# A change to a kernel

A Trainium2 kernel in raw Bass. Each change is traced through the code before it is run; then its result is given, and at the end why.

## The inputs

From the reference program:

~~~python
D_MODEL = 1024
BATCH = 1
SEQ = 256
DEPTH = 2
GRID_W = 64
CTX_LEN = 256
CHUNK = 64
SHORT_CONV = 3
GLA_HEADS = 4
GLA_DK = 128
GLA_DV = 256
GLA_GATE_RANK = 16
GLA_GATE_TAU = 16.0
SSD_HEADS = 16
SSD_HEADDIM = 64
SSD_STATE = 128
SSD_GROUPS = 2
DT_MIN = 0.001
DT_MAX = 0.1
CONF_CH = D_MODEL
CONF_KERNEL = 31
GDN_HEADS = 8
GDN_DK = 128
GDN_DV = 128
N_EXPERTS = 16
EC_CAPACITY = 2
EXPERT_FF = D_MODEL
GLA_QK = GLA_HEADS * GLA_DK
GLA_V = GLA_HEADS * GLA_DV
SSD_INNER = SSD_HEADS * SSD_HEADDIM
SSD_BC = SSD_GROUPS * SSD_STATE
GDN_QK = GDN_HEADS * GDN_DK
GDN_V = GDN_HEADS * GDN_DV
AB_SPLITS = (GLA_QK, GLA_QK, GLA_V, GLA_V, 2 * GLA_GATE_RANK, SSD_INNER, SSD_INNER, SSD_BC, SSD_BC, 2 * SSD_HEADS)
IN_AB = 2 * GLA_QK + 2 * GLA_V + 2 * GLA_GATE_RANK + 2 * SSD_INNER + 2 * SSD_BC + 2 * SSD_HEADS
AB_MIX = GLA_V + SSD_INNER
CD_SPLITS = (CONF_CH, CONF_CH, GDN_QK, GDN_QK, GDN_V, GDN_V, 2 * GDN_HEADS, 2 * GDN_HEADS)
CD_MIX = CONF_CH + GDN_V
~~~

The reference program's inputs, by name, type and shape:

~~~text
x: float32 [1, 256, 1024]
c: float32 [1, 1024]
ctx: float32 [1, 256, 1024]
c_ctx: float32 [1024]
mod_w: float32 [2, 1024, 6144]
mod_b: float32 [2, 6144]
norm1_g: float32 [2, 1024]
norm2_g: float32 [2, 1024]
ab_w_in: float32 [1, 1024, 5696]
ab_b_in: float32 [1, 5696]
ab_w_out: float32 [1, 2048, 1024]
ab_b_out: float32 [1, 1024]
gla_w_gate2: float32 [1, 2, 16, 512]
gla_b_gate2: float32 [1, 2, 512]
gla_norm_g: float32 [1, 1024]
ssd_conv_w: float32 [1, 3, 1536]
ssd_conv_b: float32 [1, 1536]
ssd_dt_bias: float32 [1, 2, 16]
ssd_a_log: float32 [1, 2, 16]
ssd_d: float32 [1, 16]
ssd_norm_g: float32 [1, 1024]
cd_w_in: float32 [1, 1024, 6176]
cd_b_in: float32 [1, 6176]
cd_w_out: float32 [1, 2048, 1024]
cd_b_out: float32 [1, 1024]
conf_dw_w: float32 [1, 31, 1024]
conf_dw_b: float32 [1, 1024]
conf_ln_g: float32 [1, 1024]
conf_ln_b: float32 [1, 1024]
gdn_conv_w: float32 [1, 3, 3072]
gdn_a_log: float32 [1, 2, 8]
gdn_dt_bias: float32 [1, 2, 8]
gdn_norm_g: float32 [1, 1024]
moe_router: float32 [2, 1024, 16]
moe_w1: float32 [2, 16, 1024, 1024]
moe_w3: float32 [2, 16, 1024, 1024]
moe_w2: float32 [2, 16, 1024, 1024]
final_norm_g: float32 [1024]
~~~

## The kernel

This version passes the check below. Parts that the changes do not touch are left out, as marked.

~~~python
from contextlib import ExitStack
import concourse.bass as bass
from concourse import mybir
ALU = mybir.AluOpType
ACT = mybir.ActivationFunctionType
F32 = mybir.dt.float32
I32 = mybir.dt.int32
BF16 = mybir.dt.bfloat16
AX = mybir.AxisListType
P = 128
D = 1024
KD = D // P
SEQ = 256
T = 2 * SEQ
NT = T // P
# ... lines 16 to 22 left out
E, CAP = 16, 32
# ... lines 24 to 43 left out
CD_HALVES = {9: (1, 0), 18: (1, 1), 28: (2, 0), 32: (2, 1)}
# ... lines 45 to 70 left out
    def mod(layer, r):
        return [(f"mod{layer}{r}", i, 1) for i in range(2)]
# ... lines 73 to 80 left out
    halves = mod(1, 1) + mod(1, 2)
# ... lines 82 to 86 left out
NORM_ACT = 6
# ... lines 88 to 91 left out
        self.groups = weight_groups()
# ... lines 93 to 100 left out
def hybrid_backbone(nc, A, out):
    rg = Ring()
    assert tuple(rg.place[rg.first[f"moe{layer}"]] % RING for layer in range(2)) == MOE_SLOT
    with ExitStack() as ctx:
        def sem(name):
            return ctx.enter_context(nc.semaphore(name))
        def sb(name, shape, dt=F32, stack=ctx):
            return stack.enter_context(nc.sbuf_tensor(name, shape, dt))
        bank01 = ctx.enter_context(nc.psum_tensor("bank01", [P, 2, 512], F32))
        bank23 = ctx.enter_context(nc.psum_tensor("bank23", [P, 2, 512], F32))
        ps = [bank01[:, 0, :], bank01[:, 1, :], bank23[:, 0, :], bank23[:, 1, :]] \
# ... lines 112 to 114 left out
        hT = sb("hT", [P, KD, T])
        cols = sb("cols", [P, NCOLS])
        modT = sb("modT", [P, 2, 12, 4, 2])
        afac = sb("afac", [P, 2, 2, KD, 2])
        ident = sb("ident", [P, P])
        ones = sb("ones", [P, P])
        m_far = sb("m_far", [P, 2, P], BF16)
        identb = sb("identb", [P, P], BF16)
        rst64 = sb("rst64", [P, T])
        rst128 = sb("rst128", [P, T])
        small = sb("small", [P, T])
        rstd = sb("rstd", [P, T])
        iota1 = sb("iota1", [P, CAP])
        gbias = sb("gbias", [P, KD, 2])
        act_c = sb("act_c", [P, KD, 32])
# ... lines 130 to 135 stand in the diff
            return modT[:, layer, 2 * part + k // 4, k % 4, s:s + 1]
        with ExitStack() as st:
# ... lines 138 to 160 left out
            with ExitStack() as s2:
# ... lines 162 to 168 left out
                s_in = sb("s_in", [P, 3, T], F32, s2)
                row1 = sb("row1", [P, T], F32, s2)
# ... lines 171 to 176 stand in the diff
                dskI = hT[:, 0:4, :].rearrange("p a (b c) -> p (a b) c", c=P)
                wv = [mrow[:, :], rstd[:, :]]
# ... lines 179 to 181 left out
        with ExitStack() as st:
            xgs = sb("xgs", [P, 2, 2, KD, P], F32, st)
            htok = sb("htok", [P, NT, D], F32, st)
# ... lines 185 to 189 left out
            router = rst64[:, 0:KD * 32].rearrange("p (k e) -> p k e", e=32)
            aff = sb("aff", [P, NT, E], F32, st)
            affc = sb("affc", [P, 2, 48], F32, st)
# ... lines 193 to 195 left out
            lgT = pgate[:, 0, 0, 0:P]
# ... lines 197 to 199 left out
            xg = [[xgs[:, b, s, :, :] for s in range(2)] for b in range(2)]
            yex = [pgate[:, s, :, :].rearrange("p a b -> p (a b)") for s in range(2)]
            sil = [small[:, :], mrow[:, :]]
        with ExitStack() as st:
# ... lines 204 to 215 left out
            pmask = sb("pmask", [P, 5, 64], F32, st)
# ... lines 217 to 222 stand in the diff
            cacc2 = wk[:, 3:5, :]
            gsig = [rstd[:, 256 * i:256 * i + 256] for i in range(2)]
# ... lines 225 to 251 left out
        w_used = sem("w_used")
# ... lines 253 to 257 left out
        S = {}
        def sg(name):
            if name not in S:
                S[name] = sem(name)
            return S[name]
# ... lines 263 to 268 left out
        def ring_quarters(layer, gi, q, n=1):
            at = ring_place(layer, gi, q) % (4 * RING)
            return ring[:, :, :, :].rearrange("p a b n -> p (a b) n")[:, at:at + n, :].rearrange("p b n -> p (b n)")
        def load_experts(sp, first, layer):
# ... lines 273 to 281 left out
            def free(gi, q):
                g, k = order[order.index((gi, q)) - 4 * RING]
                if k == 3:
                    sp.wait_ge(w_used, first + g + 1)
                else:
                    sp.wait_ge(sg("quarter_used"), 36 * Q * layer + 3 * g + k + 1)
            if layer == 0:
                sp.wait_ge(sg("ssd_y"), 8)
                sp.dma_start(early[:, :], part(last, 0, 4096)).then_inc(early_in, 16)
                sp.wait_ge(sg("prod_done"), out_product(2, 7))
                half_of(0, 0)
                sp.wait_ge(w_used, first - RING + 1)
                half_of(0, 2)
# ... lines 295 to 301 stand in the diff
                whole(0)
# ... lines 303 to 308 left out
                sp.dma_start(hT[:, :, 0:SEQ], part(RING, 0, 2048).rearrange("p (k t) -> p k t", t=SEQ)).then_inc(spare_in, 16)
# ... lines 310 to 313 left out
                sp.wait_ge(w_used, first + 2 - RING + 1)
                half_of(2, 2)
                sp.wait_ge(sg("x_ready"), 3)
# ... lines 317 to 323 stand in the diff
            for gi in range(RING, 12 * Q):
# ... lines 325 to 366 left out
        PLAN = {"gla": plan("gla", AB_GLA, GLA_KINDS, "ab_b", 0), "ssd": plan("ssd", AB_SSD, SSD_KINDS, "ab_b", len(AB_GLA)),
                "cd": plan("cd", CD_ALL, CD_KINDS, "cd_b", 0)}
        PAIRS = [PLAN["gla"][j:j + 2] for j in range(1, 17, 2)] + [PLAN["ssd"][j:j + 2] for j in range(0, 20, 2)]
# ... lines 370 to 386 left out
        def mixed(u, n):
            return (0 if u < GLA_PAIRS else 12) + 4 * u + n
# ... lines 389 to 392 left out
        def out_product(v, n):
            return 7 * len(PAIRS) + OUT_ORDER.index((v, n)) + 1
# ... lines 395 to 398 left out
        def out_part(v, n):
            if n in (1, 5):
                return (small if n == 1 else sqb)[:, SEQ * (v % 2):SEQ * (v % 2) + SEQ]
# ... lines 402 to 408 stand in the diff
        mixed_out = {1: [bmc[:, i, SEQ * j:SEQ * j + SEQ] for i in range(2) for j in range(2)]
# ... lines 410 to 415 left out
        def out_weights(c):
            return slot(rg.first["about"] + c // 4)[:, c % 4, :].rearrange("p (k c) -> p k c", k=16)
# ... lines 418 to 445 left out
        def norm_tokens(cw, g):
            n = cw // 4
# ... lines 448 to 456 stand in the diff
            return 16 * layer + 2 * len(streams) * q + b
        @block.sync
        def _(sp):
# ... lines 460 to 469 left out
            for half in range(2):
                sp.wait_ge(sg("out_ready"), half + 1)
                sp.dma_start(out.rearrange("(k p) t -> p k t", p=P)[:, 4 * half:4 * half + 4, :],
                             hT[:, 4 * half:4 * half + 4, SEQ:T]).then_inc(sg("out_written"), 16)
            sp.wait_ge(sg("out_written"), 32)
        @block.tensor
        def _(pe):
            mm = nc.tensor.matmul
            def group_in(n):
                pe.wait_ge(landed[n % RING], rg.landed[n])
# ... lines 480 to 486 stand in the diff
                    pe.wait_ge(sg("mod_row_copied"), 3 * layer + r)
                for kh in halves:
                    if layer == 0 and r == 0 and kh == 1:
                        keep_warm(14, 0)
                    n = rg.at[f"mod{layer}{r}", kh]
                    group_in(n)
                    w = slot(n).rearrange("p g (k n) -> p g k n", k=4)
                    for k in range(4):
                        for g in range(4):
# ... lines 496 to 510 stand in the diff
                    nc.tensor.transpose(ps[7][:, q * P:(q + 1) * P], mrow[:, q * P:(q + 1) * P], ident[:, :])
                pe.drain().then_inc(sg("mod_turned"), 1)
            def modulation(layer, r):
                modulation_rows(layer, r)
                modulation_turn(layer, r)
            def cd_between(j):
                if j == 24:
                    gdn_gates()
                if j in CD_HALVES:
                    r, kh = CD_HALVES[j]
# ... lines 521 to 525 left out
            def norm(cw):
                for j in range(KD):
                    k = j // 2 + (KD // 2 if j % 2 else 0)
                    pe.wait_ge(sg("norm_squares2" if j % 2 else "norm_squared"), j // 2 + 1)
                    for g in range(4):
                        last = mm(ps[7][32 * g:32 * g + 32, 0:cw // 4], ones[:, 0:32], hT[:, k, norm_tokens(cw, g)],
                                  start=(j == 0), stop=(j == KD - 1), tile_position=(0, 32 * g))
                last.then_inc(sg("norm_sums"), 1)
            def norm_spread(i, cw):
                n = cw // 4
                pe.wait_ge(sg("norm_inverse"), i + 1)
                for g in range(4):
                    last = mm(norm_bank(i)[:, n * g:n * g + n], ident[:, 32 * g:32 * g + 1].broadcast_to([P, P]), rstd[:, 0:n],
                              start=True, stop=True, skip_group_check=True)
                last.then_inc(sg("norm_spread"), 1)
            def norm_sum(i, k, cw):
                pe.wait_ge(sg("norm_squared"), KD // 2 + 8 * (i - 1) + k + 1)
                for g in range(4):
                    last = mm(norm_bank(i)[32 * g:32 * g + 32, 0:cw // 4], ones[:, 0:32], hT[:, k, norm_tokens(cw, g)],
# ... lines 545 to 550 stand in the diff
# ... lines 551 to 555 left out
            def pair(u, hook):
                a, b = PAIRS[u]
                wa, wb = weights(a), weights(b)
# ... lines 559 to 639 left out
                def turns(u, n):
                    if u > GLA_PAIRS and n:
                        p = PAIRS[u - 1][n - 1]
                        if p["turn"] is not None:
                            turn(p)
# ... lines 645 to 1030 left out
            def out_projection_cd():
# ... lines 1032 to 1056 left out
                for c in range(4):
# ... lines 1058 to 1068 stand in the diff
                                                    5: (1, 1, 0, mixed_out[1], True),
# ... lines 1070 to 1106 left out
                    last.then_inc(sg("prod_done"), 1)
                for v, n in OUT_ORDER:
                    product(v, n)
                    if (v, n) == (0, 1):
                        pe.wait_ge(sg("ssd_squares"), 8)
# ... lines 1112 to 1162 stand in the diff
                    if q >= Q or b >= 2 * len(streams):
# ... lines 1164 to 1169 stand in the diff
                        pe.wait_ge(sg("moe_added"), 8 * (Q * layer + q - 1))
# ... lines 1171 to 1241 left out
                def turn_gates(u):
                    if u >= 2 * len(streams):
                        return
                    s, half = streams[u // 2], u % 2
# ... lines 1246 to 1248 left out
                    for r in range(2):
                        for tt in range(2):
                            last = nc.tensor.transpose(ps[5 + half][:, 256 * r + P * tt:256 * r + P * tt + P],
# ... lines 1252 to 1262 stand in the diff
                    if n:
# ... lines 1264 to 1271 left out
                    pe.wait_ge(sg("moe_xg"), gathered(layer, streams, q + 1, 0))
# ... lines 1273 to 1325 left out
            ssd_gates()
# ... lines 1327 to 1334 stand in the diff
            keep_warm(3, 5)
            project(PLAN["cd"], ready=2, between=cd_between)
            pe.wait_ge(sg("turn_copied"), counts["turn"])
# ... lines 1338 to 1344 stand in the diff
        @block.scalar
        def _(act):
# ... lines 1347 to 1349 left out
            def modulation(layer, r):
                act.wait_ge(sg("mod_rows"), 3 * layer + r + 1)
                if 3 * layer + r:
                    act.wait_ge(sg("mod_turned"), 3 * layer + r)
                act.drain()
                A_(mrow[:, :], ps[6][:, :], ACT.Copy).then_inc(sg("mod_row_copied"), 1)
            def norm(i, layer, which, cw):
                if i == 0:
                    act.wait_ge(consts_in, 48)
                    for k in range(KD // 2):
# ... lines 1360 to 1374 stand in the diff
                        cc = slice(s * SEQ, (s + 1) * SEQ)
                        last = A_(hT[:, k, cc], hT[:, k, cc], ACT.Identity, bias=mod(layer, 3 * which, k, s),
                                  scale=afac[:, layer, which, k, s:s + 1])
                    last.then_inc(sg("h_ready"), 1)
# ... lines 1379 to 1620 left out
            def out_projection_ab():
                for v, n in COPIES:
# ... lines 1623 to 1625 left out
                    A_(out_part(v, n), out_banks(v)[{1: 0, 5: 1, 6: 0, 4: 3}[n]], ACT.Copy).then_inc(sg("out_copied"), 1)
            def out_projection(layer, streams):
                act.wait_ge(sg("out_bias"), 1)
                for c in range(8):
# ... lines 1630 to 1632 left out
                    for s in streams:
# ... lines 1634 to 1656 stand in the diff
# ... lines 1657 to 1666 left out
                def result(q, hd):
                    act.wait_ge(w_used, used(layer, q, 10 + hd))
                    if layer + q:
                        act.wait_ge(sg("moe_sum"), 8 * (Q * layer + q))
                    for s in streams:
# ... lines 1672 to 1677 stand in the diff
# ... lines 1678 to 1781 left out
            act.dma_start(vbias[:, :, :].rearrange("p e c -> p (e c)"), A["gla_bv"].broadcast_to([P, 8 * P])).then_inc(consts_in, 16)
# ... lines 1783 to 1785 left out
            act.dma_start(router[:, :, :], A["router"][0]).then_inc(sg("router_in"), 16)
# ... lines 1787 to 1790 left out
# ... lines 1791 to 1799 stand in the diff
            project(PLAN["cd"], dest, lambda p: 0.0, between=gate_softplus)
            act.wait_ge(sg("glu_done"), KD)
            act.dma_start(router[:, :, :], A["router"][1]).then_inc(sg("router_in"), 16)
# ... lines 1803 to 1810 stand in the diff
        def _(dve):
            V = nc.vector
            def modulation(layer, r):
                dve.wait_ge(sg("mod_turned"), 3 * layer + r + 1)
                src = ps[7][:, :].rearrange("p (q g s) -> p g q s", q=4, g=4)[:, :, :, 0:2]
                bias = col(f"mod_b{layer}", 16 * r, 16).rearrange("p (g q) -> p g q", g=4).unsqueeze(3).broadcast_to([P, 4, 4, 2])
                V.tensor_tensor(modT[:, layer, 4 * r:4 * r + 4, :, :], src, bias, ALU.add)
                dve.drain().then_inc(sg("mod_added"), 1)
                if r != 1:
                    w = r // 2
                    sc = modT[:, layer, 6 * w + 2:6 * w + 4, :, :].rearrange("p a b s -> p (a b) s")
                    g = col("norm1" if w == 0 else "norm2", 8 * layer, 8).unsqueeze(2).broadcast_to([P, KD, 2])
                    V.scalar_tensor_tensor(afac[:, layer, w, :, :], sc, 1.0, g, ALU.add, ALU.mult).then_inc(sg("afac_ready"), 1)
            def squares(cw):
                for k in range(KD // 2, KD):
                    xk = x[:, k, T - cw:T]
                    V.tensor_tensor(hT[:, k, T - cw:T], xk, xk, ALU.mult).then_inc(sg("norm_squares2"), 1)
            def inverse_root(i, cw):
                n = cw // 4
                dve.wait_ge(sg("norm_sums"), i + 1)
# ... lines 1831 to 1837 stand in the diff
                    squares(cw)
                inverse_root(i, cw)
                for k in range(KD):
                    V.tensor_tensor(hT[:, k, c0:T], x[:, k, c0:T], norm_bank(i)[:, 0:cw], ALU.mult).then_inc(sg("norm_scaled"), 1)
                if i == 0:
                    return
                layer, which = i // 2, i % 2
                dve.wait_ge(sg("afac_ready"), 2 * layer + which + 1)
                dve.drain()
                for k in range(NORM_ACT, KD):
                    for s in range(c0 // SEQ, 2):
                        cc = slice(s * SEQ, (s + 1) * SEQ)
                        last = V.tensor_scalar(hT[:, k, cc], hT[:, k, cc], afac[:, layer, which, k, s:s + 1], mod(layer, 3 * which, k, s), ALU.mult, ALU.add)
                    last.then_inc(sg("h_shifted"), 1)
# ... lines 1852 to 1901 left out
                V.scalar_tensor_tensor(to, pair_banks(u)[bank], p["bias"], src, ALU.add, ALU.add).then_inc(sg("pair_out"), 1)
# ... lines 1903 to 2045 left out
            def gdn():
# ... lines 2047 to 2188 left out
                for g in range(4):
                    og2 = q_t[:, 2 * g:2 * g + 2, :, :]
                    V.tensor_tensor(og2, og2, onr[:, 2 * g:2 * g + 2, :].unsqueeze(3).broadcast_to([P, 2, 2, P]), ALU.mult).then_inc(sg("head_normed"), 1)
# ... lines 2192 to 2197 left out
            def final():
                inverse_root(4, SEQ)
                for k in range(KD):
# ... lines 2201 to 2206 stand in the diff
                lat, ctx_ = slice(SEQ, T), slice(0, SEQ)
                dve.drain()
                dve.wait_ge(sg("weights_mixed"), out_mixed(0, 0))
# ... lines 2210 to 2221 left out
                for v in range(4):
                    for n, (half, s, bank, product, copy) in enumerate(((0, 0, 2, 2, 1), (0, 1, 1, 3, 6), (1, 1, 0, 7, 5), (1, 0, 0, 7, 4))):
                        c, cc = 2 * v + half, slice(SEQ * s, SEQ * s + SEQ)
# ... lines 2225 to 2230 stand in the diff
                        dve.drain()
                        last = V.tensor_tensor(hT[:, c, cc], x[:, c, cc], x[:, c, cc], ALU.mult)
# ... lines 2233 to 2235 left out
            def out_projection(layer, streams, bias):
                for s in streams:
                    for h in range(2):
                        last = V.tensor_tensor(gbias[:, 4 * h:4 * h + 4, s], modT[:, layer, 4 + h, :, s], col(bias, 4 * h, 4), ALU.mult)
                last.then_inc(sg("out_bias"), 1)
# ... lines 2241 to 2246 stand in the diff
                dve.drain().then_inc(sg("x_ready"), 1)
            def route(layer, streams):
                n = 2 * len(streams)
                tl = slice(NT - n, NT)
# ... lines 2251 to 2258 stand in the diff
                V.tensor_reduce(rowst[:, 0, tl], lg, AX.X, ALU.max)
                dve.drain()
                V.tensor_tensor(aff[:, tl, :], lg, over_experts(rowst[:, 0, tl]), ALU.subtract).then_inc(sg("logits_shifted"), 1)
                dve.wait_ge(sg("aff_exp"), layer + 1)
# ... lines 2263 to 2267 left out
                dve.drain()
# ... lines 2269 to 2276 stand in the diff
                bufs = [affT, pickw[:, 0, :], pickw[:, 1, :], pickw[:, 0, :], pickw[:, 1, :]]
# ... lines 2278 to 2287 left out
                dve.drain().then_inc(sg("affinities"), 1)
                dve.wait_ge(sg("aff_turned"), 2 * layer + 2)
                V.tensor_copy(slotT[:, :, :], ps[4][:, 0:96].rearrange("p (a b) -> p a b", a=2))
                dve.drain()
                for e0, ne in ((0, 4), (4, E - 4)):
                    for s in streams:
                        for tt in range(2):
                            pv = pick[:, s, tt, CAP * e0:CAP * (e0 + ne)].rearrange("p (e c) -> p e c", e=ne)
# ... lines 2296 to 2301 stand in the diff
                                        aff[:, 2 * s + tt, :].unsqueeze(2).broadcast_to([P, E, CAP]), ALU.mult)
                dve.drain().then_inc(sg("picks"), 1)
                for i, s in enumerate(streams):
                    for half in range(2):
                        dve.wait_ge(sg("gates_turned"), 4 * layer + 2 * i + half + 1)
                        V.tensor_copy(gateT[:, s, 2 * half:2 * half + 2, :], ps[5 + half][:, :].rearrange("p (q t) -> p q t", q=2)).then_inc(sg("gates_copied"), 1)
                dve.drain().then_inc(sg("routed"), 1)
            def experts(layer, streams):
                def hidden(q, hf):
                    dve.wait_ge(w_used, used(layer, q, 4 * hf + 3))
# ... lines 2312 to 2500 left out
            project_ssd(dest, ssd_taps)
# ... lines 2502 to 2508 stand in the diff
            dve.wait_ge(sg("cd_consts"), 1)
            project(PLAN["cd"], dest, cd_taps, between=gate_softplus)
# ... lines 2511 to 2517 stand in the diff
        @block.gpsimd
        def _(pool):
# ... lines 2520 to 2546 left out
            def mix_weights(u):
                wa, wb = [weights(p) for p in PAIRS[u]]
                a11, a12, a21, a22 = wa[:, 0:4, :], wa[:, 4:8, :], wb[:, 0:4, :], wb[:, 4:8, :]
                pool.wait_ge(sg("prod_done"), 7 * u + 1)
                G.tensor_tensor(a11, a11, a21, ALU.subtract).then_inc(sg("weights_mixed"), 1)
                pool.drain()
                G.tensor_tensor(a21, a21, a22, ALU.add).then_inc(sg("weights_mixed"), 1)
                pool.wait_ge(sg("prod_done"), 7 * u + 3)
                pool.drain()
                G.tensor_tensor(a22, a22, a11, ALU.subtract).then_inc(sg("weights_mixed"), 1)
                pool.drain()
                G.tensor_tensor(a12, a12, a22, ALU.subtract).then_inc(sg("weights_mixed"), 1)
            def mix_h():
# ... lines 2560 to 2562 left out
                for to, a, b in ((t1, [hT[:, k, l] for k in range(4)], [hT[:, k, c] for k in range(4)]),
                                 (t2, [hT[:, 4 + k, l] for k in range(4)], t1), (t4, [hT[:, 4 + k, c] for k in range(4)], t2),
                                 (t3, [hT[:, 4 + k, l] for k in range(4)], [hT[:, k, l] for k in range(4)])):
# ... lines 2566 to 2576 stand in the diff
# ... lines 2577 to 2581 left out
                    elif n == 2:
                        pool.wait_ge(sg("prod_done"), out_product(v, 1))
# ... lines 2584 to 2600 left out
                        G.tensor_tensor(v, v, vbias[:, e, :], ALU.add).then_inc(sg("weights_mixed"), 1)
# ... lines 2602 to 2664 left out
            def gdn():
# ... lines 2666 to 2670 left out
# ... lines 2671 to 2676 stand in the diff
# ... lines 2677 to 2802 left out
    for gi, (name, half, kh) in enumerate(MOE_ORDER):
# ... lines 2804 to 2824 left out
        "router": np.tile(a["moe_router"].reshape(2, KD, P, E).transpose(0, 2, 1, 3), 2),
# ... lines 2826 to 2841 left out
~~~

## The check

Each version is built for the chip and then run in the instruction-level simulator with its race detector on. The run must end, and the outputs must be finite and agree with the reference within bounds. A version can fail by a data race, a semaphore race, a deadlock, NaN or inf, wrong values, a read of memory that it has not written, or a refusal by the build. The simulator fills memory that was never written with NaN and refuses most reads of bytes that still belong to an earlier tile.

## Change 1, to the kernel above

~~~diff
--- before.py
+++ after.py
@@ -130,6 +130,8 @@
         mrow = sb("mrow", [P, 512])
         dsk = sb("dsk", [P, SH])
         table = sb("table", [P, 1])
+        bcol = sb("bcol", [P, 1])
+        rtok = sb("rtok", [P, NT])
         def col(name, i=0, n=1):
             return cols[:, COL_AT[name] + i:COL_AT[name] + i + n]
         def mod(layer, part, k, s):
@@ -171,6 +173,7 @@
                 sqb = sb("sqb", [P, T], F32, s2)
                 dtT, acT, dtw, cdec, eal, albuf, nacT = [sb(f"ssd_g{i}", [P, NT, 64], F32, s2) for i in range(7)]
                 alog_e = sb("alog_e", [P, 1], F32, s2)
+                shift0 = sb("shift0", [P, P], F32, s2)
                 dtc, ac, sp_w, sp_l, sp_z, sp_u = [x[:, i, :] for i in range(6)]
                 cbs = [x[:, 6, :], x[:, 7, :]]
                 mats = [x[:, i, :] for i in (0, 2, 3, 4, 5)] + [row1[:, :], hT[:, 6, :], hT[:, 7, :]]
@@ -217,6 +220,7 @@
             emask = sb("emask", [P, 2, P], F32, st)
             trim = sb("trim", [P, 2, 64], F32, st)
             id64 = sb("id64", [P, 64], F32, st)
+            bdiag = [shift0[:, :], emask[:, 0, :]]
             conf = x[:, :, 0:SEQ]
             wkf = wk[:, :, :].rearrange("p a b -> p (a b)")
             cpad2 = wkf[:, 0:4 * (SEQ + 2)].rearrange("p (a b c) -> p a b c", a=2, b=2)
@@ -295,7 +299,7 @@
                 sp.dma_start(xgs[:, 1, :, :, :].rearrange("p s k c -> p (s k c)"), part(RING, 4096, 2048)).then_inc(spare_in, 16)
                 whole(1)
                 whole(2)
-                sp.wait_ge(sg("htok_turned"), 2 * NT)
+                sp.wait_ge(sg("norm_sums"), 2)
                 sp.dma_start(hT[:, :, :].rearrange("p k t -> p (k t)"), part(RING, 0, 4096)).then_inc(spare_in, 16)
             else:
                 sp.wait_ge(sg("gdn_O"), KD)
@@ -317,7 +321,7 @@
                 sp.dma_start(xgs[:, 1, 0, :, :].rearrange("p k c -> p (k c)"), part(RING, 7168, 1024)).then_inc(spare_in, 16)
                 sp.dma_start(htok[:, 0:2, :].rearrange("p t n -> p (t n)"), part(RING + 1, 0, 2048)).then_inc(spare_in, 16)
                 sp.dma_start(x[:, :, 0:SEQ], part(RING + 1, 2048, 2048).rearrange("p (k t) -> p k t", t=SEQ)).then_inc(spare_in, 16)
-                sp.wait_ge(sg("htok_turned"), 3 * NT)
+                sp.wait_ge(sg("norm_sums"), 4)
                 sp.dma_start(hT[:, :, SEQ:T], part(RING, 2048, 2048).rearrange("p (k t) -> p k t", t=SEQ)).then_inc(spare_in, 16)
                 sp.wait_ge(sg("logits_turned"), 2)
                 sp.dma_start(pgate[:, 0, :, :].rearrange("p a c -> p (a c)"), part(RING + 1, 4096, 1024)).then_inc(spare_in, 16)
@@ -402,7 +406,7 @@
             return nacT[:, :, :].rearrange("p t r -> p (t r)") if n == 4 else mrow[:, 0:SEQ]
         COPIES = [(0, 1), (0, 5), (1, 1), (1, 5)] + [(v, n) for v in range(2) for n in (6, 4)] \
             + [(v, n) for v in (2, 3) for n in (1, 5, 6, 4)]
-        OUT_MIX = [(0, 1), (1, 1), (0, 0), (0, 2), (1, 2), (0, 4), (0, 3), (1, 4), (1, 3), (2, 1), (2, 2), (2, 4), (2, 3),
+        OUT_MIX = [(0, 1), (1, 1), (0, 0), (0, 2), (1, 2), (0, 4), (0, 3), (1, 4), (1, 3), (2, 1), (2, 2), (2, 4), (2, 3), (4, 1), (4, 0),
                    (3, 1), (3, 2), (3, 4), (3, 3)]
         def out_mixed(v, n):
             return mixed(len(PAIRS), 0) + OUT_MIX.index((v, n)) + 1
@@ -448,9 +452,17 @@
             return slice(T - cw + n * g, T - cw + n * g + n)
         def h_wait(eng, i, k):
             if i and k >= NORM_ACT:
-                eng.wait_ge(sg("h_shifted"), (KD - NORM_ACT) * (i - 1) + k - NORM_ACT + 1)
+                eng.wait_ge(sg("h_shifted"), k - NORM_ACT + 1)
             else:
-                eng.wait_ge(sg("h_ready"), (KD + NORM_ACT * (i - 1) if i else 0) + k + 1)
+                eng.wait_ge(sg("h_ready"), (KD if i else 0) + k + 1)
+        def folded(s):
+            return rst64[:, 256 * s:256 * s + 256].rearrange("p (k e) -> p k e", e=32)
+        def router_folded(layer):
+            return mixed(len(PAIRS), 0) + len(OUT_MIX) + 1 if layer else out_mixed(4, 0)
+        def turns(layer):
+            return [(half, t) for half in range(2) for t in range(2 * layer, NT)]
+        def turn_bank(layer, m):
+            return ps[1 + m % 2 + (m >= 6)]
         def out_scaled_at(layer, c):
             return (k_t[:, c % 2, :, :].rearrange("p t c -> p (t c)") if layer else s_in[:, c % 2, :])
         def gathered(layer, streams, q, b):
@@ -480,7 +492,7 @@
             def keep_warm(n, bank):
                 for _ in range(n):
                     mm(ps[bank][:, 0:P], ident[:, :], ident[:, :], start=True, stop=True, skip_group_check=True)
-            def modulation_rows(layer, r, halves=(0, 1)):
+            def modulation_rows(layer, r, halves=(0, 1), between=None):
                 if layer == 0 and r == 0:
                     pe.wait_ge(sg("cond_ready"), 1)
                 else:
@@ -496,15 +508,20 @@
                             last = mm(ps[6][32 * g:32 * g + 32, :], act_c[:, 4 * kh + k, :], w[:, g, k, :],
                                       start=(kh == 0 and k == 0), stop=(kh == 1 and k == 3),
                                       tile_position=(0, 32 * g))
-                        if kh == 0 and r == 0 and k == 1 + 2 * (1 - layer):
+                        if k == 3:
+                            last.then_inc(w_used, 1)
+                        if kh == 0 and r == 0 and layer == 0 and k == 3:
                             norm_spread(layer, T)
-                    last.then_inc(w_used, 1)
+                        if between is not None:
+                            between(kh, k)
                 if halves[-1] == 1:
                     pe.drain().then_inc(sg("mod_rows"), 1)
             def modulation_turn(layer, r):
                 pe.wait_ge(sg("mod_row_copied"), 3 * layer + r + 1)
-                if r == 0:
-                    pe.wait_ge(sg("norm_scaled"), KD * (layer + 1))
+                if r == 0 and layer == 0:
+                    pe.wait_ge(sg("norm_scaled"), KD)
+                elif r == 0:
+                    pe.wait_ge(sg("norm_ms"), 2)
                 if layer or r:
                     pe.wait_ge(sg("mod_added"), 3 * layer + r)
                 for q in range(4):
@@ -545,6 +562,46 @@
                               start=(k == 0), stop=(k == KD - 1), tile_position=(0, 32 * g))
                 if k == KD - 1:
                     last.then_inc(sg("norm_sums"), 1)
+            def logit_shift(layer):
+                pe.wait_ge(sg("router_in"), 16 * (layer + 1))
+                for k in range(KD):
+                    for g in range(4):
+                        mm(ps[4][32 * g:32 * g + 32, 0:2], router[:, k, :], modT[:, layer, 6 + k // 4, k % 4, :],
+                           start=(k == 0), stop=(k == KD - 1), tile_position=(0, 32 * g))
+            def logit(layer, k):
+                if k == 0:
+                    pe.wait_ge(sg("weights_mixed"), router_folded(layer))
+                n = 64 if layer else P
+                for g in range(4):
+                    last = mm(ps[4][32 * g:32 * g + 32, 0:n], folded(1 if layer else g // 2)[:, k, :],
+                              x[:, k, norm_tokens(SEQ if layer else T, g)], start=(k == 0), stop=(k == KD - 1), tile_position=(0, 32 * g))
+                if k == KD - 1:
+                    last.then_inc(sg("logits"), 1)
+            def turn_logits(layer):
+                def groups(v, h):
+                    return v.rearrange("p (t h r) -> p t h r", h=2, r=32)[:, :, h, :]
+                def halves(bank, left, right, start, stop):
+                    for h in range(2):
+                        last = mm(bank[64 * h:64 * h + 64, 64:128].rearrange("p (t r) -> p t r", r=32), left, groups(right, h),
+                                  start=start, stop=stop, skip_group_check=True, tile_position=(0, 64 * h))
+                    return last
+                if layer:
+                    halves(ps[3], ones[:, 0:64], bdiag[1], True, False)
+                    pe.wait_ge(sg("logits_copied"), 2)
+                    halves(ps[3], lgT[:, 0:64], ident, False, True).then_inc(sg("logits_turned"), 1)
+                    halves(ps[0], rstd[:, 0:64], ident, True, True)
+                else:
+                    mm(ps[3][:, 0:P], ones[:, :], bdiag[0], start=True, stop=False)
+                    pe.wait_ge(sg("logits_copied"), 1)
+                    mm(ps[3][:, 0:P], lgT, ident[:, :], start=False, stop=True).then_inc(sg("logits_turned"), 1)
+                    mm(ps[0][:, 0:P], rstd[:, 0:P], ident[:, :], start=True, stop=True)
+            def turn_tokens(layer, m):
+                half, t = turns(layer)[m]
+                if m >= 2:
+                    pe.wait_ge(sg("htok_copied"), 8 * layer + min(m - 1 + m // 6, 6))
+                for k in range(4):
+                    last = nc.tensor.transpose(turn_bank(layer, m)[:, k * P:(k + 1) * P], x[:, 4 * half + k, t * P:(t + 1) * P], ident[:, :])
+                last.then_inc(sg("htok_turned"), 1)
             def gla_gate(n):
                 h, d = n // 2, n % 2
                 if n == 0:
@@ -1058,11 +1115,16 @@
                     chunk(c, 8)
                 for c in range(4, 8):
                     chunk(c, 0)
+                    if c == 4:
+                        logit_shift(1)
                     if c == 7:
                         for k in range(7):
                             norm_sum(3, k, SEQ)
+                        for k in range(7):
+                            logit(1, k)
                     chunk(c, 8)
                 norm_sum(3, 7, SEQ)
+                logit(1, 7)
             def out_projection_ab():
                 def product(v, n):
                     bank, half, k0, right, start = {1: (0, 0, 0, [mixA[:, k, 0:SEQ] for k in range(8)], True),
@@ -1112,51 +1174,46 @@
                         mm(ps[4], ones[:, :], squared[3], start=False, stop=True).then_inc(sg("ssd_sums"), 1)
                     if n == 7 and v % 2:
                         pe.drain().then_inc(w_used, 1)
+                    if (v, n) == (1, 7):
+                        logit_shift(0)
                     if (v, n) == (3, 4):
                         for k in range(6):
                             norm_sum(1, k, T)
+                        for k in range(6):
+                            logit(0, k)
                 for k in (6, 7):
                     norm_sum(1, k, T)
-            def route(layer, streams):
-                tiles = [t for t in range(NT) if t // 2 in streams]
-                def turn_tokens(i, t):
-                    for half in range(2):
-                        m = 2 * i + half + 8 * layer
-                        if i >= 1:
-                            pe.wait_ge(sg("htok_copied"), m - 1)
-                        for k in range(4):
-                            last = nc.tensor.transpose(ps[1 + half][:, k * P:(k + 1) * P],
-                                                       hT[:, 4 * half + k, t * P:(t + 1) * P], ident[:, :])
-                        last.then_inc(sg("htok_turned"), 1)
+                    logit(0, k)
+            def route(layer):
+                def turn_affinities():
+                    pe.wait_ge(sg("affinities"), 2 * layer + 1)
+                    for tt in range(2):
+                        last = nc.tensor.transpose(ps[3][0:48, tt * P:(tt + 1) * P], affc[:, tt, :], ident[:, :])
+                    last.then_inc(sg("aff_turned"), 1)
+                def between(kh, k):
+                    if (kh, k) == (0, 1):
+                        turn_logits(0)
+                    if (kh, k) == (0, 3):
+                        turn_affinities()
                 if layer:
                     keep_warm(7, 5)
-                    norm_spread(3, SEQ)
-                    keep_warm(3, 5)
-                pe.wait_ge(sg("router_in"), 16 * (layer + 1))
-                for k in range(KD):
-                    h_wait(pe, 2 * layer + 1, k)
-                    for t in tiles:
-                        last = mm(ps[0][32 * t:32 * t + 32, 0:P], router[:, k, :], hT[:, k, t * P:t * P + P],
-                                  start=(k == 0), stop=(k == KD - 1), tile_position=(0, 32 * t))
-                last.then_inc(sg("logits"), 1)
-                turn_tokens(0, tiles[0])
-                pe.wait_ge(sg("logits_copied"), layer + 1)
-                nc.tensor.transpose(ps[3][:, 0:P], lgT, ident[:, :]).then_inc(sg("logits_turned"), 1)
-                if layer == 0:
-                    modulation_turn(1, 0)
-                for i, t in enumerate(tiles):
-                    if i:
-                        turn_tokens(i, t)
-                keep_warm(6 if layer else 2, 5)
-                pe.wait_ge(sg("affinities"), 2 * layer + 1)
-                for tt in range(2):
-                    last = nc.tensor.transpose(ps[3][0:48, tt * P:(tt + 1) * P], affc[:, tt, :], ident[:, :])
-                last.then_inc(sg("aff_turned"), 1)
-                keep_warm(26, 5)
+                    turn_logits(1)
+                    keep_warm(8, 5)
+                    turn_affinities()
+                else:
+                    modulation_rows(1, 0, between=between)
+                for m in range(4):
+                    turn_tokens(layer, m)
+                if layer:
+                    keep_warm(14, 5)
                 pe.wait_ge(sg("affinities"), 2 * layer + 2)
                 for tt in range(2):
                     last = nc.tensor.transpose(ps[4][:, 48 * tt:48 * tt + 48], pickw[:, 1, tt * P:(tt + 1) * P], ident[0:48, 0:48])
                 last.then_inc(sg("aff_turned"), 1)
+                if layer == 0:
+                    modulation_turn(1, 0)
+                    turn_tokens(0, 4)
+                    turn_tokens(0, 5)
             def experts(layer, streams):
                 first = rg.first[f"moe{layer}"]
                 def gather(q, b):
@@ -1164,6 +1221,10 @@
                         return
                     half, s = b // len(streams), streams[b % len(streams)]
                     no = gathered(layer, streams, q, b)
+                    if q == 0 and b in (0, ns):
+                        pe.wait_ge(sg("htok_copied"), 8 * layer + 2 * ns * (half + 1))
+                    if q + layer == 0 and b == 1:
+                        pe.wait_ge(sg("mod_added"), 4)
                     if b >= 2:
                         pe.wait_ge(sg("moe_xg"), no - 1)
                     elif q > 0:
@@ -1252,11 +1313,13 @@
                                                        pgate[:, s, tt, (2 * half + r) * P:(2 * half + r + 1) * P], ident[:, :])
                     last.then_inc(sg("gates_turned"), 1)
                 ns = len(streams)
-                keep_warm(2 if layer else 3, 5)
+                keep_warm(2 * layer, 5)
                 pe.wait_ge(sg("picks"), 3 * layer + 1)
-                pe.wait_ge(sg("htok_copied"), 8 * layer + 4 * ns)
                 for b in range(ns):
                     gather(0, b)
+                if layer == 0:
+                    turn_tokens(0, 6)
+                    turn_tokens(0, 7)
                 for q in range(Q):
                     n = 2 * (Q * layer + q)
                     pe.wait_ge(sg("moe_xg"), gathered(layer, streams, q, ns))
@@ -1327,8 +1390,7 @@
             modulation(0, 2)
             ssd()
             out_projection_ab()
-            modulation_rows(1, 0)
-            route(0, (0, 1))
+            route(0)
             experts(0, (0, 1))
             keep_warm(8, 5)
             norm_spread(2, T)
@@ -1338,7 +1400,7 @@
             pe.wait_ge(sg("proj_evacuated"), counts["tile"])
             gdn()
             out_projection_cd()
-            route(1, (1,))
+            route(1)
             experts(1, (1,))
             keep_warm(5, 5)
             norm_spread(4, SEQ)
@@ -1360,15 +1422,13 @@
                         A_(hT[:, k, T - cw:T], x[:, k, T - cw:T], ACT.Square).then_inc(sg("norm_squared"), 1)
                 act.wait_ge(sg("norm_ms"), i + 1)
                 A_(rstd[:, 0:cw // 4], rstd[:, 0:cw // 4], ACT.Sqrt).then_inc(sg("norm_root"), 1)
-                if i in (1, 3):
-                    A_(table[:, :], ones[:, 0:1], ACT.Exp)
                 if i == 0:
                     modulation(0, 0)
                 if layer is None:
                     return
                 act.wait_ge(sg("afac_ready"), 2 * layer + which + 1)
                 for k in range(NORM_ACT if i else KD):
-                    act.wait_ge(sg("norm_scaled"), 8 * i + k + 1)
+                    act.wait_ge(sg("norm_scaled"), 4 * i + k + 1)
                     for s in range(2):
                         if s == 0 and cw < T:
                             continue
@@ -1634,23 +1694,35 @@
                         cc = slice(s * SEQ, (s + 1) * SEQ)
                         last = A_(out_scaled_at(layer, c)[:, cc], ps[c % 4][:, cc], ACT.Identity, bias=gbias[:, c, s:s + 1], scale=mod(layer, 2, c, s))
                     last.then_inc(sg("out_copied"), 1)
-            def route(layer, streams):
-                n = 2 * len(streams)
-                for m in range(2 * n):
-                    t = (NT - n) + m // 2
-                    act.wait_ge(sg("htok_turned"), 8 * layer + m + 1)
-                    A_(htok[:, t, 512 * (m % 2):512 * (m % 2) + 512], ps[1 + m % 2][:, :], ACT.Copy).then_inc(sg("htok_copied"), 1)
-                    if m == 1:
-                        act.wait_ge(sg("logits_shifted"), layer + 1)
-                        A_(aff[:, NT - n:NT, :], aff[:, NT - n:NT, :], ACT.Exp).then_inc(sg("aff_exp"), 1)
+            def token_copy(layer, m):
+                half, t = turns(layer)[m]
+                act.wait_ge(sg("htok_turned"), 8 * layer + m + 1)
+                if m == 0:
+                    A_(rtok[:, 2 * layer:NT], ps[0][:, 0:P].rearrange("p (t r) -> p t r", r=32)[:, 2 * layer:NT, 0], ACT.Copy)
+                    act.drain()
+                A_(htok[:, t, 512 * half:512 * half + 512], turn_bank(layer, m)[:, :], ACT.Identity, scale=rtok[:, t:t + 1]).then_inc(sg("htok_copied"), 1)
+            def route(layer):
+                cw = SEQ if layer else T
+                act.wait_ge(sg("norm_ms"), 2 * layer + 2)
+                A_(rstd[:, 0:cw // 4], rstd[:, 0:cw // 4], ACT.Sqrt).then_inc(sg("norm_root"), 1)
+                A_(table[:, :], ones[:, 0:1], ACT.Exp)
+                act.wait_ge(sg("logits_shifted"), layer + 1)
+                A_(aff[:, 2 * layer:NT, :], aff[:, 2 * layer:NT, :], ACT.Exp).then_inc(sg("aff_exp"), 1)
+                if layer == 0:
+                    modulation(1, 0)
+                for m in range(4 if layer else 6):
+                    token_copy(layer, m)
+                act.wait_ge(sg("afac_ready"), 2 * layer + 2)
             def experts(layer, streams):
                 def gather(q, b):
                     if q >= Q or b >= 2 * len(streams):
                         return
                     half, s = b // len(streams), streams[b % len(streams)]
                     act.wait_ge(sg("gathered"), gathered(layer, streams, q, b) + 1)
-                    A_(xg[q % 2][s][:, 4 * half:4 * half + 4, :], ps[(4, 7)[b % 2]].rearrange("p (k c) -> p k c", k=4),
-                       ACT.Copy).then_inc(sg("moe_xg"), 1)
+                    for k in range(4 * half, 4 * half + 4):
+                        last = A_(xg[q % 2][s][:, k, :], ps[(4, 7)[b % 2]][:, (k % 4) * P:(k % 4) * P + P], ACT.Identity,
+                                  bias=mod(layer, 3, k, s), scale=afac[:, layer, 1, k, s:s + 1])
+                    last.then_inc(sg("moe_xg"), 1)
                 def gate(q, hf):
                     n = 2 * (Q * layer + q) + hf
                     act.wait_ge(w_used, used(layer, q, 4 * hf + 1))
@@ -1672,6 +1744,9 @@
                         last = A_(yex[s][:, 512 * hd:512 * hd + 512], ps[(5 if hd == 0 else 2) + s], ACT.Copy)
                     last.then_inc(sg("moe_ycopied"), 1)
                 for b in range(4):
+                    if layer == 0 and b == 2:
+                        token_copy(0, 6)
+                        token_copy(0, 7)
                     gather(0, b)
                 for q in range(Q):
                     gate(q, 0)
@@ -1791,9 +1866,7 @@
             act.wait_ge(sg("head_mixed"), GH + 2)
             act.dma_start(x[:, :, :], A["xT"].rearrange("(k p) t -> p k t", p=P)).then_inc(sg("x_again"), 16)
             out_projection_ab()
-            norm(1, 0, 1, T)
-            modulation(1, 0)
-            route(0, (0, 1))
+            route(0)
             experts(0, (0, 1))
             norm(2, 1, 0, T)
             act.wait_ge(sg("cd_consts"), 1)
@@ -1803,8 +1876,7 @@
             act.wait_ge(sg("conf_ready"), 1)
             gdn()
             out_projection(1, (1,))
-            norm(3, 1, 1, SEQ)
-            route(1, (1,))
+            route(1)
             experts(1, (1,))
             norm(4, None, None, SEQ)
         @block.vector
@@ -1831,7 +1903,8 @@
                 V.tensor_scalar(rstd[:, 0:n], norm_bank(i)[:, 0:n], 1.0 / D, 1e-6, ALU.mult, ALU.add).then_inc(sg("norm_ms"), 1)
                 dve.wait_ge(sg("norm_root"), i + 1)
                 V.reciprocal(rstd[:, 0:n], rstd[:, 0:n]).then_inc(sg("norm_inverse"), 1)
-                dve.wait_ge(sg("norm_spread"), i + 1)
+                if i % 2 == 0:
+                    dve.wait_ge(sg("norm_spread"), i // 2 + 1)
             def norm(i, cw):
                 c0 = T - cw
                 if i == 0:
@@ -2201,6 +2274,12 @@
                     V.scalar_tensor_tensor(hT[:, k, SEQ:T], x[:, k, SEQ:T], col("final", k), norm_bank(4)[:, 0:SEQ], ALU.mult, ALU.mult)
                     if k % 4 == 3:
                         dve.drain().then_inc(sg("out_ready"), 1)
+            def router_shift(layer):
+                for r in (slice(0, 64), slice(64, 128)):
+                    s = 1 if layer or r.start else 0
+                    V.tensor_copy(bcol[r, :], ps[4][r, s:s + 1])
+                dve.drain()
+                V.tensor_scalar(bdiag[layer], ident[:, :], bcol[:, 0:1], None, ALU.mult)
             def out_projection_ab():
                 def mix(to, a, b):
                     return V.tensor_tensor(to, a, b, ALU.subtract)
@@ -2225,6 +2304,8 @@
                         y = s_in[:, n // 2, SEQ * (n % 2):SEQ * (n % 2) + SEQ]
                         dve.wait_ge(sg("prod_done"), out_product(v, product))
                         dve.wait_ge(sg("out_copied"), COPIES.index((v, copy)) + 1)
+                        if (v, n) == (2, 0):
+                            router_shift(0)
                         V.scalar_tensor_tensor(y, out_banks(v)[bank], col("ab_bout", c), out_part(v, copy), ALU.add, ALU.add).then_inc(sg("pair_out"), 1)
                         dve.drain()
                         V.scalar_tensor_tensor(x[:, c, cc], y, mod(0, 2, c, s), x[:, c, cc], ALU.mult, ALU.add)
@@ -2241,6 +2322,8 @@
                 for c in range(8):
                     dve.wait_ge(sg("out_copied"), len(COPIES) + c + 1)
                     cc = slice(0 if 0 in streams else SEQ, T)
+                    if c == 4:
+                        router_shift(1)
                     last = V.tensor_tensor(x[:, c, cc], x[:, c, cc], out_scaled_at(layer, c)[:, cc], ALU.add).then_inc(sg("out_added"), 1)
                     dve.drain()
                     V.tensor_tensor(hT[:, c, cc], x[:, c, cc], x[:, c, cc], ALU.mult).then_inc(sg("norm_squared"), 1)
@@ -2251,8 +2334,10 @@
                 def over_experts(v):
                     return v.unsqueeze(2).broadcast_to([P, n, E])
                 V.memset(affc[:, :, :], 0.0)
+                inverse_root(2 * layer + 1, 256 * len(streams))
+                dve.drain()
                 dve.wait_ge(sg("logits"), layer + 1)
-                V.tensor_copy(lgT, ps[0][:, 0:P])
+                V.tensor_tensor(lgT[:, 0:64 * len(streams)], ps[4][:, 0:64 * len(streams)], rstd[:, 0:64 * len(streams)], ALU.mult)
                 dve.drain().then_inc(sg("logits_copied"), 1)
                 dve.wait_ge(sg("logits_turned"), layer + 1)
                 lg = ps[3][:, 0:P].rearrange("p (t r) -> p t r", t=NT)[:, tl, 0:E]
@@ -2269,8 +2354,6 @@
                 for s in streams:
                     V.tensor_copy(affc[:, :, 32 * s:32 * s + E], aff[:, 2 * s:2 * s + 2, :])
                 dve.drain().then_inc(sg("affinities"), 1)
-                if layer == 0:
-                    modulation(1, 0)
                 dve.wait_ge(sg("aff_turned"), 2 * layer + 1)
                 V.tensor_copy(affT, ps[3][0:48, 0:SEQ])
                 dve.drain()
@@ -2296,6 +2379,8 @@
                             V.tensor_tensor(pv, slotT[:, tt, 32 * s + e0:32 * s + e0 + ne].unsqueeze(2).broadcast_to([P, ne, CAP]),
                                             iota1[:, :].unsqueeze(1).broadcast_to([P, ne, CAP]), ALU.is_equal)
                     dve.drain().then_inc(sg("picks"), 1)
+                    if layer + e0 == 0:
+                        modulation(1, 0)
                 for s in streams:
                     for tt in range(2):
                         V.tensor_tensor(pgate[:, s, tt, :].rearrange("p (e c) -> p e c", e=E), pick[:, s, tt, :].rearrange("p (e c) -> p e c", e=E),
@@ -2502,7 +2587,6 @@
             ssd_gates()
             ssd()
             out_projection_ab()
-            norm(1, T)
             route(0, (0, 1))
             experts(0, (0, 1))
             norm(2, T)
@@ -2511,7 +2595,6 @@
             dve.drain()
             gdn()
             out_projection(1, (1,), "cd_bout")
-            norm(3, SEQ)
             route(1, (1,))
             experts(1, (1,))
             final()
@@ -2566,11 +2649,19 @@
                     for k in range(4):
                         last = G.tensor_tensor(to[k], a[k], b[k], ALU.subtract)
                     pool.drain().then_inc(sg("weights_mixed"), 1)
+            def fold_router(layer, s):
+                pool.wait_ge(sg("router_in"), 16 * (layer + 1))
+                pool.wait_ge(sg("afac_ready"), 2 * layer + 2)
+                return G.tensor_tensor(folded(s), router[:, :, :], afac[:, layer, 1, :, s].unsqueeze(2).broadcast_to([P, KD, 32]), ALU.mult)
             def mix_out():
                 for v, n in OUT_MIX:
-                    wa, wb = out_weights(2 * v), out_weights(2 * v + 1)
-                    a11, a12, a21, a22 = wa[:, 0:8, :], wa[:, 8:16, :], wb[:, 0:8, :], wb[:, 8:16, :]
-                    if n == 0:
+                    if v < 4:
+                        wa, wb = out_weights(2 * v), out_weights(2 * v + 1)
+                        a11, a12, a21, a22 = wa[:, 0:8, :], wa[:, 8:16, :], wb[:, 0:8, :], wb[:, 8:16, :]
+                    if v == 4:
+                        pool.wait_ge(sg("prod_done"), out_product(2, 1))
+                        last = fold_router(0, n)
+                    elif n == 0:
                         pool.wait_ge(sg("ssd_y"), 8)
                         pool.wait_ge(sg("ssd_gated"), 8)
                         for i, to in enumerate((bmc, cmc)):
@@ -2671,6 +2762,7 @@
                 pool.wait_ge(sg("gate_gap"), 2)
                 pool.wait_ge(sg("gate_exps"), 2)
                 pool.wait_ge(w_used, rg.at["cd", 48] + 1)
+                fold_router(1, 1).then_inc(sg("weights_mixed"), 1)
                 G.memset(Yt[0:64, 1, :, 64:128], 0.0)
                 pool.drain()
                 G.memset(Yt[64:128, 0, :, 0:64], 0.0)
~~~

### Trace

1. Hunks, in order.
- New SBUF tensors `bcol`, `rtok`, `shift0`; `bdiag = [shift0, emask[:, 0, :]]`.
- SP: two expert loads into `hT` now follow `norm_sums` 2 and 4 instead of `htok_turned`.
- `OUT_MIX` gains (4,1), (4,0); `h_wait` is recounted; new `folded` (in `rst64`), `router_folded`, `turns`, `turn_bank` (ps[1..3]).
- PE `modulation_rows`: `w_used` moves to `k == 3`, `between` hook, no `norm_spread` for layer 1; `modulation_turn(1,0)` follows `norm_ms` 2.
- PE new: `logit_shift`, `logit` (ps[4]), `turn_logits` (ps[3], ps[0]), `turn_tokens` (from `x`); `route` rewritten; gather waits on `htok_copied`, `mod_added`.
- ACT: `norm_scaled` recount, `token_copy`, `route`, gather with scale and bias; norm 1 and 3 removed.
- DVE: `norm_spread` wait for even i, `router_shift`, `inverse_root` in `route`, `lgT` as a product, `modulation(1,0)` moved; norm 1 and 3 removed.
- Pool: `fold_router` writes `folded(s)`, increments `weights_mixed`.

2. Do the counts still fit? `norm_scaled` comes from DVE norm 0 (1..8) and norm 2 (9..16). ACT with i=2 waits 8+k+1 = 9..14. `h_ready`: 8 from norm 0, 6 from norm 2; `h_wait` with i=2 asks 9..14, `h_shifted` 1..2. `norm_spread` is raised for i=0, 2, 4; DVE asks 1, 2, 3. `norm_sums` is 2 after norm 1 and 4 after norm 3. `htok_turned` and `htok_copied`: 8 in layer 0, 4 in layer 1. All targets are reached.

3. `hT` load after `norm_sums` 2. The removed waits covered PE reading `hT` for logits and turns; these now read `x`. The last reader is `norm_sum(1, 7)`, whose final matmul carries the increment. The Trainium skill (TensorE: Matmul & The Clock Gate) states that matmuls complete in program order. ACT norm 1 and DVE norm 1, which wrote `hT`, are gone. The load is ordered.

4. `fold_router`: `router` is `rst64[:, 0:256]` and `folded(0)` is the same 256 columns; `folded(1)` is 256:512. Order (4,1) then (4,0): the first reads `router` into 256:512, the second scales it in place. PE `logit_shift(0)` reads `router` after product (1,7). Pool waits `prod_done >= out_product(2, 1)`. That covers the read if (2,1) follows (1,7) in `OUT_ORDER`, which is left out. Whether a drain stands between these two Pool mixes also rests on lines left out. In layer 1 `fold_router(1, 1)` writes only 256:512, so `router` stays raw for `logit_shift(1)`. `afac_ready` 2 comes from `modulation(0, 2)`, 4 from `modulation(1, 2)` during the cd projection; both precede.

5. `router_shift(0)`: ps[4] columns 0:2 written after (1,7); DVE reads at (v,n)=(2,0) after `prod_done >= out_product(2, 2)`. PE overwrites ps[4] with `logit(0, 0)` after (3,4), behind `norm_sum(1, 5)`, which waits `norm_squared` 4+0+5+1 = 10. Chunk 5 squares come from v=2 on DVE, after `router_shift`. The overwrite is ordered. `bcol` is written, drained, then read as a pointer scalar. Layer 1: `logit_shift(1)` sits between `chunk(4, 0)` and `chunk(4, 8)`; DVE waits `out_copied` for c=4; `norm_sum(3, 6)` waits for chunk 6 squares before `logit(1, 0)`.

6. Values of `turn_logits(0)`. `logit` puts tile g in quadrant g: ps[4][32g+e, tok]. `rstd[:, 0:128]` has the same quadrant layout, so `lgT` is scaled per token. `ones.T @ diag(bcol)` gives column 32g+e the shift term, stream 0 for rows 0:64 and stream 1 above. `lgT.T @ ident` adds the logits. Only this group is open in ps[3]. `rstd.T @ ident` in ps[0] gives `rtok` at column 32t. Layer 1: group g holds tokens 256+64g; half h takes groups h and h+2 into columns 64:128, which is tile 2+t, token row 64h+j. The layout fits `lg[:, tl, 0:E]`.

7. Reads of `rstd` and `x` by PE. `turn_logits` reads `rstd` after `logits_copied`, which DVE raises after the reciprocal and a drain. `x` for `logit(0, k)` follows `norm_sum(1, k)`, whose wait follows the write of `x[:, c]` and a drain.

8. `rtok` copy from ps[0]. ACT waits `htok_turned >= 1`, raised on a transpose issued after the ps[0] matmul. A drain precedes its use as scale. The next PE write of ps[0] is in experts, after the gather wait `htok_copied >= 4`.

9. Turn banks, layer 0: m=0..5 use ps[1], ps[2] in turn; m=6 gives 1+0+1 = ps[2]; m=7 gives ps[3]. Waits: m=2..5 ask 1..4 (copy m-2). m=6 asks min(6,6)=6, which covers copy 5 of ps[2]. m=7 asks 6; the DVE read of ps[3] into `affT` precedes `affinities` 2, which PE has waited on. Gather: b=0 asks 4 (half 0), b=2 asks 8. Layer 1: ns=1, b=0 asks 10, b=1 asks 12.

10. Is there a cycle? ACT: `logits_shifted` 1, exp, then `modulation(1,0)` waiting `mod_rows` 4. PE `modulation_rows(1,0)` waits `logits_copied` at (0,1), `affinities` 1 at (0,3); DVE supplies these with `norm_root` 2 and `aff_exp` 1, both before ACT's modulation. PE then turns 0..3, ACT copies them. PE waits `affinities` 2, then `mod_row_copied` 4, `norm_ms` 2, `mod_added` 3. DVE raises `picks` 1, then `modulation(1,0)` gives `mod_added` 4. ACT gathers 0, 1, copies 6, 7 after PE turns them. No instruction waits on a later one.

11. ps[7] and ps[6]. `modulation_turn(1,0)` writes ps[7]; if norm 1 sums lie there, `norm_ms` 2 orders the DVE read. Gather b=1 writes ps[7] after `mod_added` 4. `norm_bank` is left out, so a clash of ps[6] rows with the norm 1 sums cannot be checked.

12. `mrow`. The hunk prints `mrow[:, 0:SEQ]` as `out_part` for n=6, read by DVE up to v=3. ACT overwrites `mrow` only after `norm_ms` 2, raised later by DVE. `sil[1]` is `mrow`; experts start after gathers that PE issues behind the turn.

13. `shift0` lives in stack `s2`, while `lgT`, `affc`, `htok` belong to a later stack and may share its bytes. PE reads `bdiag[0]` inside route. DVE runs `memset(affc)` at the head of route with no wait tied to that read; `lgT` is written beside it too. `shift0` is declared last among the printed `s2` tensors, after several KiB-sized ones. The addresses depend on shapes left out, so an overlap cannot be formed. The same holds for `emask[:, 0, :]` in layer 1 and the SP loads into `xgs` and `htok`.

14. ACT gather reads `afac[:, layer, 1]` after `afac_ready >= 2*layer+2`; DVE wrote `modT` shift and `afac` before that increment. Empty capacity slots would receive the bias; expert choice with `CAP` 32 fills each slot. Operands: DVE takes one PSUM input; Pool touches SBUF only; `bcol` halves start at partitions 0 and 64. SBUF grows by about 0.6 KiB.

15. Weighing. No printed line shows a certain fault: counts, banks and values close. The possible faults, in order, are an overlap of `shift0` or `emask` with route buffers, then the Pool in-place fold against `logit_shift(0)`; both would be data races and rest on lines left out. The riskiest new access is the in-place write of `folded(0)`, ordered after PE's read in `logit_shift(0)` by `pool.wait_ge(sg("prod_done"), out_product(2, 1))`. The version is expected to pass.

Verdict before the run: it passes the check (chance of passing: 62 in 100).

### Result

The version passed the check.

## Why change 1 passed

A near version failed with a data race:

~~~text
PsumBankConflict: PSUM bank conflict (core 0): PE WRITE(bank23) and the earlier Activation READ(bank23) both use PSUM bank 2, partitions 0-31, and nothing orders them: the earlier instruction is Activation instruction #400 and engine PE is only synchronized with Activation instructions through #399.
Prior Instruction I-9965 : ACT Activation wait:S[htok_turned]>=6 out=[dt.float32@htok_set+1536:[[4096, 128], [1, 512]]] in=[dt.float32@bank23_set:[[1024, 128], [1, 512]], 0, dt.float32@rtok_set+1:[[4, 128], [1, 1]], 0] func=ActivationFunctionType.Identity  update:S[htok_copied]++1
[cut]
~~~

From that version to this one:

~~~diff
--- before.py
+++ after.py
@@ -599,5 +599,5 @@
                 half, t = turns(layer)[m]
                 if m >= 2:
-                    pe.wait_ge(sg("htok_copied"), 8 * layer + m - 1)
+                    pe.wait_ge(sg("htok_copied"), 8 * layer + min(m - 1 + m // 6, 6))
                 for k in range(4):
                     last = nc.tensor.transpose(turn_bank(layer, m)[:, k * P:(k + 1) * P], x[:, 4 * half + k, t * P:(t + 1) * P], ident[:, :])
@@ -1314,5 +1314,5 @@
                     last.then_inc(sg("gates_turned"), 1)
                 ns = len(streams)
-                keep_warm(2 if layer else 3, 5)
+                keep_warm(2 * layer, 5)
                 pe.wait_ge(sg("picks"), 3 * layer + 1)
                 for b in range(ns):
@@ -1699,5 +1699,5 @@
                 act.wait_ge(sg("htok_turned"), 8 * layer + m + 1)
                 if m == 0:
-                    A_(rtok[:, :], (ps[0][:, 64:192] if layer == 0 else ps[0][:, 0:128]).rearrange("p (t r) -> p t r", r=32)[:, :, 0], ACT.Copy)
+                    A_(rtok[:, 2 * layer:NT], ps[0][:, 0:P].rearrange("p (t r) -> p t r", r=32)[:, 2 * layer:NT, 0], ACT.Copy)
                     act.drain()
                 A_(htok[:, t, 512 * half:512 * half + 512], turn_bank(layer, m)[:, :], ACT.Identity, scale=rtok[:, t:t + 1]).then_inc(sg("htok_copied"), 1)
~~~

The tightest place is bank reuse in `turn_tokens` for layer 0. `turn_bank` returns `ps[1 + m % 2 + (m >= 6)]`, so turns 0 to 5 alternate ps[1] and ps[2], turn 6 lands in ps[2] and turn 7 in ps[3]. Turn 6 thus overwrites the bank of turn 5, not of turn 4. ScalarE copy m raises `htok_copied` to m+1, so copy 5 has finished only at 6.

The near version waited for `8 * layer + m - 1`, which is 5 at m=6. Its message names that reader: the activation behind `htok_turned>=6` (m=5), reading `bank23` in bank 2, with PE synchronized one activation short. The PE write is cut from the message, but the printed waits place it in turn 6: the activation just before copy 5 is copy 4, only turn 6 waited for count 5, and turn 7 already waited for 6. The other two differing lines touch ps[5] and ps[0], not bank 2.

This version waits for `min(m - 1 + m // 6, 6)`, which is 6 at m=6 and at m=7. ps[3] holds no token copy, so turn 7 needs no more.

The rule comes from the Trainium skill (PSUM — Partial Sum Buffer): two engines on one bank and quadrant at once raise a collision error, and colliding reads return wrong data. The missing wait would therefore be a hazard on a chip (not run). The simulator pass settles nothing about the chip.

The trace in hindsight. The forecast was right. Step 9 decided it: m=6 maps to ps[2] and needs `htok_copied` 6, which the wait gives. 

Step 15 named the in-place `folded(0)` write as riskiest, while the near version broke at the wait closed in step 9.

Steps 4, 5, 11, 13 and 14 rested on left-out lines: `OUT_ORDER`, whether a drain stands between the Pool mixes, the square increments, `norm_bank`, stack addresses and slot filling. The simulator run reported no unordered access for the fold, `shift0`, `emask` or the ps[6] rows, and values agreed.

To carry over. When a change makes a PSUM bank rotation irregular, as `turn_bank` does at m=6, list the bank of every trip and check that the wait reaches the count of that bank's last reader, since it may be the previous trip rather than the one two back.
